# A change to a kernel

A Trainium2 kernel in Tile. Each change is traced through the code before it is run; then its result is given, and at the end why.

## The inputs

From the reference program:

~~~python
D_MODEL = 1024
BATCH = 1
SEQ = 1024
DEPTH = 1
HEAD_DIM = 64
GRID_W = 64
NA_HEADS = 8
NA_KH_MAX = 8
NA_KW = 16
NA_QCB = NA_KW
NA_SPAN = 2 * NA_KW
SW_HEADS = 8
SW_KV_HEADS = 2
SW_WINDOW = 128
SW_BLOCK = 128
T5_BUCKETS = 32
T5_MAX_DIST = 128
FFN_HIDDEN = -(-8 * D_MODEL // (3 * 256)) * 256
A_W = NA_HEADS * HEAD_DIM
B_QW = SW_HEADS * HEAD_DIM
B_KVW = SW_KV_HEADS * HEAD_DIM
IN_WIDTHS = [A_W, A_W, A_W, B_QW, B_KVW, B_KVW, D_MODEL, D_MODEL]
IN_WIDTH = sum(IN_WIDTHS)
IN_SPLITS = list(np.cumsum(IN_WIDTHS)[:-1])
RMS_EPS = 1e-6
NEG_INF = -1e30
kernel_name = "hybrid_natten_swa_gated_encoder_block"
_drawn_inputs = setup_inputs
def setup_inputs(seed: int = 0) -> dict:
    key = jax.random.key(seed)
    ks = jax.random.split(key, 18)
    f32 = jnp.float32
    def w(k, shape, fan_in):
        return jax.random.normal(k, shape, f32) * fan_in ** -0.5
    def gain(k, shape):
        return 1.0 + 0.05 * jax.random.normal(k, shape, f32)
    return {
        "x": jax.random.normal(ks[0], (BATCH, SEQ, D_MODEL), f32),
        "norm_mix": gain(ks[1], (DEPTH, D_MODEL)),
        "w_in": w(ks[2], (DEPTH, D_MODEL, IN_WIDTH), D_MODEL),
        "q_norm_a": gain(ks[3], (DEPTH, HEAD_DIM)),
        "k_norm_a": gain(ks[4], (DEPTH, HEAD_DIM)),
        "rpb_a": 0.1 * jax.random.normal(ks[5], (DEPTH, 2 * NA_KH_MAX - 1, 2 * NA_KW - 1, NA_HEADS), f32),
        "q_norm_b": gain(ks[6], (DEPTH, HEAD_DIM)),
        "k_norm_b": gain(ks[7], (DEPTH, HEAD_DIM)),
        "sink_b": 1.0 + 0.5 * jax.random.normal(ks[8], (DEPTH, SW_HEADS), f32),
        "t5_table": 0.1 * jax.random.normal(ks[9], (T5_BUCKETS, SW_HEADS), f32),
        "w_branch_a": w(ks[10], (DEPTH, A_W, D_MODEL), A_W),
        "w_branch_b": w(ks[11], (DEPTH, B_QW, D_MODEL), B_QW),
        "w_out": w(ks[12], (DEPTH, D_MODEL, D_MODEL), D_MODEL),
        "norm_ffn": gain(ks[13], (DEPTH, D_MODEL)),
        "w_gate": w(ks[14], (DEPTH, D_MODEL, FFN_HIDDEN), D_MODEL),
        "w_up": w(ks[15], (DEPTH, D_MODEL, FFN_HIDDEN), D_MODEL),
        "w_down": w(ks[16], (DEPTH, FFN_HIDDEN, D_MODEL), FFN_HIDDEN),
    }
def setup_inputs(seed=0):
    import zlib
    import numpy as np
    out = dict(_drawn_inputs(seed))
    spreads = {}
    factors = {'norm_mix': 5.489,
     'q_norm_a': 8.0,
     'k_norm_a': 8.0,
     'rpb_a': 6.878,
     'q_norm_b': 8.0,
     'k_norm_b': 8.0,
     'sink_b': 8.0,
     't5_table': 8.0,
     'norm_ffn': 6.508}
    for name, (base, spread) in spreads.items():
        noise = np.random.default_rng([zlib.crc32(name.encode()), seed]).standard_normal(out[name].shape)
        drawn = base * np.exp(spread * noise) if base else spread * noise
        out[name] = __import__('jax').numpy.asarray(drawn.astype(out[name].dtype))
    for name, factor in factors.items():
        out[name] = (out[name] * factor).astype(out[name].dtype)
    return out
~~~

## The kernel

This version passes the check below. Parts that the changes do not touch are left out, as marked.

~~~python
from contextlib import ExitStack
import numpy as np
import concourse.bass as bass
import concourse.tile as tile
from concourse import mybir
from concourse.masks import make_identity
from concourse._compat import with_exitstack
F32 = mybir.dt.float32
F32R = mybir.dt.float32r
AF = mybir.ActivationFunctionType
ALU = mybir.AluOpType
AX = mybir.AxisListType
T = 1024
D = 1024
FFN = 2816
HD = 64
NEG = -1e30
EPS = 1e-6
@with_exitstack
def block_kernel(ctx, tc, x, xt, small, w_in, rpb, t5, w_ba, w_bb, w_out, w_gate, w_up, w_down,
                 onehot, swmask, namask, out):
    nc = tc.nc
    P = 128
    cst = ctx.enter_context(tc.tile_pool(name="cst", bufs=1))
    big = ctx.enter_context(tc.tile_pool(name="big", bufs=1))
    wp = ctx.enter_context(tc.tile_pool(name="wp", bufs=1))
    psp = ctx.enter_context(tc.tile_pool(name="psp", bufs=1, space=bass.MemoryType.PSUM))
    drp = ctx.enter_context(tc.tile_pool(name="drp", bufs=1, space=bass.MemoryType.DRAM))
    ctx.enter_context(tc.manual_schedule(engines={mybir.EngineType.PE}))
    BANKS = {"pj": 3, "s": 2, "t": 2, "o": 1}
    RING = ("pj", "pj", "s", "s", "t", "t", "pj", "o")
    def bank(tag, name):
        return psp.tile([P, 512], F32, tag=tag, name=name, bufs=BANKS[tag])
    def f(ap):
        return ap.bitcast(F32)
    def split(hi, lo, src, eng=None, scale=None):
        if scale is None:
            nc.scalar.copy(hi, src)
            (eng or nc.vector).tensor_tensor(lo, src, f(hi), ALU.subtract)
        else:
            nc.scalar.activation(hi, src, AF.Copy, scale=scale)
            nc.vector.scalar_tensor_tensor(lo, src, scale, f(hi), op0=ALU.mult, op1=ALU.subtract)
    NWU = 8
    def w_hi(name):
        return wp.tile([P, 512], F32R, tag="whi", name=name + "h", bufs=NWU)
    def w_lo(name):
        return wp.tile([P, 512], F32R, tag="wlo", name=name + "l", bufs=NWU)
    def w_stage(name):
        return wp.tile([P, 1024], F32, tag="wst", name=name + "s", bufs=2)
    def slot_u(nm, dt=F32):
        return big.tile([P, T], dt, tag="U", name=nm, bufs=8)
    def slot_v(nm, dt=F32):
        return big.tile([P, T], dt, tag="V", name=nm, bufs=8)
    def operand(tag, nm):
        z = big.tile([P, 2, 512], F32R, tag=tag, name=nm, bufs=16 if tag == "H" else 8)
        return z[:, 0, :], z[:, 1, :]
    def half_cols(h):
        return slice(h * 512, h * 512 + 512)
    def tok(t):
        return slice(t * P, (t + 1) * P)
    ident = cst.tile([P, P], F32, name="ident")
    make_identity(nc, ident)
    mhalf = cst.tile([P, 8], F32, name="mhalf")
    nc.gpsimd.memset(mhalf, -0.5)
    cols = cst.tile([P, 28], F32, name="cols")
    gmix = cols[:, 0:8]
# ... lines 67 to 70 left out
    def rsqrt_mean(dst, ss, n, width):
        nc.gpsimd.tensor_scalar(dst, ss, 1.0 / n, EPS, op0=ALU.mult, op1=ALU.add)
        nc.gpsimd.tensor_tensor(dst, dst, mhalf[:, :width], ALU.pow)
    ones = cst.tile([P, P], F32, name="ones")
# ... lines 75 to 78 left out
    rows_rs = cst.tile([P, 8], F32, name="rows_rs")
    rows_eps = cst.tile([P, 8], F32, name="rows_eps")
    wide_rs = [cst.tile([P, 512], F32, name=f"wide_rs{c}") for c in range(2)]
    def load_x(c, j, kk=None):
        r = slice(256 * j, 256 * j + 256) if kk is None else tok(2 * j + kk)
        dst = xts[c][j] if kk is None else xts[c][j][:, kk:kk + 1, :]
        nc.sync.dma_start(dst, xt[r, half_cols(c)].rearrange("(k p) t -> p k t", p=P))
    def feature(k, c):
        split(*h[k][c], xts[c][k // 2][:, k % 2, :], scale=gmix[:, k:k + 1])
    rows = {}
    def load_rows(t):
        rows[t] = slot_u(f"rows{t}")
        nc.sync.dma_start(rows[t], x[tok(t), :])
    def row_norm(c):
        d = slice(4 * c, 4 * c + 4)
        for t in range(4 * c, 4 * c + 4):
            nc.scalar.activation(rows[t], rows[t], AF.Square, accum_out=rows_rs[:, t:t + 1])
        nc.gpsimd.tensor_scalar(rows_rs[:, d], rows_rs[:, d], 1.0 / D, EPS, op0=ALU.mult, op1=ALU.add)
        nc.gpsimd.tensor_scalar(rows_eps[:, d], rows_rs[:, d], EPS, 1.0, op0=ALU.mult, op1=ALU.mult)
        nc.gpsimd.tensor_tensor(rows_rs[:, d], rows_rs[:, d], mhalf[:, 0:4], ALU.pow)
    def wide_norm(c, ps):
        dg = slot_u(f"diag{c}")[:, :512]
        for j in range(4):
            nc.vector.tensor_scalar_mul(dg[:, tok(j)], ident, rows_rs[:, 4 * c + j:4 * c + j + 1])
        for j in range(4):
            nc.tensor.matmul(ps[:, tok(j)], ones, dg[:, tok(j)], start=True, stop=True)
        nc.scalar.copy(wide_rs[c], ps)
    def load_small():
        nc.scalar.dma_start(cols, small)
        nc.vector.tensor_scalar_mul(nsink, nsink, -1.0)
        for b in "ab":
            nc.vector.tensor_scalar_mul(gq[b], gq[b], HD ** -0.5)
    warm = cst.tile([P, 1], F32, name="warm")
# ... lines 112 to 114 left out
    o_dram = drp.tile([8 * P, T], F32, name="o_dram")
    swe = drp.tile([8, 512], F32, name="swe")
    nae = drp.tile([64, 744], F32, name="nae")
    g_dram = drp.tile([32 * P, 512], F32, name="g_dram")
    y_dram = drp.tile([9 * P, 512], F32, name="y_dram")
    x1_dram = drp.tile([D, T], F32, name="x1_dram")
    f_dram = drp.tile([18 * P, 512], F32, name="f_dram")
    u_dram = drp.tile([77 * P, 512], F32, name="u_dram")
    vnat = drp.tile([2 * T, HD], F32, name="vnat")
    order = [("na", 0), ("sw", 0), ("na", 1), ("sw", 1), ("na", 2), ("na", 3)]
    def group_columns(kind, idx):
        if kind == "na":
            return ((128 * idx, 128), (512 + 128 * idx, 128), (1024 + 128 * idx, 128)), 2, 2
        return ((1536 + 256 * idx, 256), (2048 + 64 * idx, 64), (2176 + 64 * idx, 64)), 4, 1
    class GroupWeights:
        def __init__(self, gi, spare=()):
            self.gi, self.spare = gi, spare
            self.ranges = group_columns(*order[gi])[0]
            self.st, self.his, self.los = [], [], []
        def load(self, u):
            st = (self.spare[u - 2] if self.spare and u > 1 else w_stage(f"wg{self.gi}_{u}"))[:, :768]
            st = st.rearrange("p (k c) -> p k c", k=2)
            c0 = 0
            for off, w in self.ranges:
                nc.sync.dma_start(st[:, :, c0:c0 + w],
                                  w_in[0, u * 256:(u + 1) * 256, off:off + w].rearrange("(k p) c -> p k c", p=P))
                c0 += w
            self.st.append(st)
        def split(self, k):
            hi, lo = w_hi(f"wg{self.gi}_{k}"), w_lo(f"wg{self.gi}_{k}")
            split(hi[:, :384], lo[:, :384], self.st[k // 2][:, k % 2, :], nc.gpsimd if k % 2 and self.gi > 1 else nc.vector)
            self.his.append(hi)
            self.los.append(lo)
        def all(self):
            for u in range(4):
                self.load(u)
                self.split(2 * u)
                self.split(2 * u + 1)
            return self
    groups = {}
    ready = set()
    att = {}
    def pop(pending):
        if pending:
            pending.pop(0)()
            if len(pending) == 1:
                pending.pop(0)()
    def projection(gi, weights, pending, after=None):
# ... lines 163 to 165 left out
        _, nq, nk = group_columns(kind, idx)
# ... lines 167 to 175 left out
        def layout(s0):
            sw = kind == "sw"
            def rev_put(z, own, oth, src, g):
                if sw:
                    def to(z, rows):
                        return z[rows, :].rearrange("p (b r h x) -> p b r h x", b=8, r=2, h=2)[:, :, :, 1 - s0 // 4, :]
                    src = src.rearrange("p (b r x) -> p b r x", b=8, r=2)[:, :, ::-1, ::-1]
                else:
                    def to(z, rows):
                        return z[rows, s0 * P:(s0 + 4) * P].rearrange("p (b x) -> p b x", b=4)
                    src = src.rearrange("p (b x) -> p b x", b=4)[:, :, ::-1]
                nc.scalar.activation(to(z, own), src, AF.Copy, scale=g)
                nc.vector.scalar_tensor_tensor(to(z, oth), src, g, f(to(z, own)), op0=ALU.mult, op1=ALU.subtract)
            def spot(tp, rows, j):
                return tp[rows, :].rearrange("p (r s c) -> p s r c", s=4, r=16)[:, j] if sw else tp[rows, tok(j)]
            def rows16(z):
                return z.rearrange("p (r x) -> p r x", r=16) if sw else z
            def put(z, rows):
                if not sw:
                    return z[rows, s0 * P:(s0 + 4) * P]
                return z[rows, :].rearrange("p (r h x) -> p r h x", r=16, h=2)[:, :, s0 // 4, :]
            def put_both(z, own, oth, src, g):
                nc.scalar.activation(put(z, own), rows16(src), AF.Copy, scale=g)
                nc.vector.scalar_tensor_tensor(put(z, oth), rows16(src), g, f(put(z, own)),
                                               op0=ALU.mult, op1=ALU.subtract)
            def pair(p_):
                tq = bank("pj", f"tq{gi}_{s0}_{p_}")
                for j in range(4):
                    nc.tensor.transpose(spot(tq, slice(0, P), j), qns[s0 + j][:, tok(p_)], ident)
                for e in range(2):
                    own, oth = slice(e * HD, e * HD + HD), slice(HD - e * HD, 2 * HD - e * HD)
                    rev_put(q[2 * p_ + e], own, oth, tq[own, :], gq[b][own, :])
            def keys():
                tk = bank("pj" if gi else "o", f"tk{gi}_{s0}")
                for j in range(4):
                    nc.tensor.transpose(spot(tk, slice(0, nk * HD), j), qns[s0 + j][:, nq * HD:nqk], ident)
                for e in range(nk):
                    own, oth = slice(e * HD, e * HD + HD), slice(HD - e * HD, 2 * HD - e * HD)
                    put_both(k1[e], own, oth, tk[own, :], gk[b][own, :])
                    for c in ([slice(0, T)] if s0 and kind == "sw" else
                              [slice(s0 * P, s0 * P + 512)] if kind == "na" else []):
                        nc.sync.dma_start(f(k2[e][oth, c]), f(k1[e][own, c]))
                        nc.sync.dma_start(f(k2[e][own, c]), f(k1[e][oth, c]))
            def done():
                if s0 == 4:
                    if late_v:
                        split(v[0][:, :, 0, :], v[0][:, :, 1, :], late_v.pop())
                    ready.add(gi)
            return [keys] + [lambda p_=p_: pair(p_) for p_ in range(nq // 2)] + [done]
        def multiply(ps, t, k):
            lh, ll = (z[:, tok(t % 4)] for z in h[k][t // 4])
            nc.tensor.matmul(ps[:, :384], lh, his[k][:, :384], start=(k == 0), stop=False)
            nc.tensor.matmul(ps[:, :384], lh, los[k][:, :384], start=False, stop=False)
            nc.tensor.matmul(ps[:, :384], ll, his[k][:, :384], start=False, stop=(k == 7))
        def finish(tiles):
            norms = {}
            for t, ps in tiles:
                ss = norms[t] = ap.tile([P, 8], F32, tag="ss", name=f"ss{gi}_{t}", bufs=4)
                qn = ap.tile([P, 320], F32, tag="qn", name=f"qn{gi}_{t}", bufs=5)
# ... lines 235 to 241 left out
            for t, ps in tiles:
# ... lines 243 to 249 left out
                else:
                    vs = ap.tile([P, HD], F32, tag="vs", name=f"vs{gi}_{t}", bufs=2)
# ... lines 252 to 284 left out
        for t in range(8):
            ps = bank("pj", f"pj{gi}_{t}")
            for k in range(8):
# ... lines 288 to 292 left out
                if after and t == 7 and k:
                    after.split(k - 1)
                    if k in (2, 4):
                        after.load(k // 2 + 1)
                if gi == 1 and t in (2, 3) and k == 7:
                    wide_norm(t - 2, bank("pj", f"wide{t}"))
                yield 0.489
            pending += finish([(t, ps)])
            if after and t == 7:
                after.split(7)
    def load_units(nm, src, n):
        st = w_stage(nm).rearrange("p (k c) -> p k c", c=P)
        nc.sync.dma_start(st[:, :n, :], src.rearrange("(k p) c -> p k c", p=P))
        blocks = []
        for u in range(n // 4):
            hi, lo = w_hi(f"{nm}_{u}"), w_lo(f"{nm}_{u}")
            split(hi, lo, st[:, 4 * u:4 * u + 4, :].rearrange("p k c -> p (k c)"))
            blocks += [(hi[:, tok(kk)], lo[:, tok(kk)]) for kk in range(4)]
        return blocks
    def product(ps, blocks, moving):
        n = len(blocks)
        for k, ((wh, wl), (mh, ml)) in enumerate(zip(blocks, moving)):
            nc.tensor.matmul(ps, wh, mh, start=(k == 0), stop=False)
            nc.tensor.matmul(ps, wh, ml, start=False, stop=False)
            nc.tensor.matmul(ps, wl, mh, start=False, stop=(k == n - 1))
            yield 0.648
    def run(gen):
        for _ in gen:
            pass
    def gate_weights(br, d):
        off = (2304, 3328)[br] + d * P
        return load_units(f"wg{br}{d}", w_in[0, :, off:off + P], 8)
    def gate_rows(d, br, half):
        row = (4 * d + 2 * br + half) * P
        return g_dram[row:row + P, :]
    def plain_gate(d, br, wg, step=None):
        for half in range(2):
            pg = bank("pj", f"pg{d}_{br}_{half}")
            for k, cost in enumerate(product(pg, wg, [h[k][half] for k in range(8)])):
                if step:
                    step(half, k)
                yield cost
            raw = wp.tile([P, 512], F32, tag=("whi", "wlo")[half], name=f"graw{d}_{br}_{half}", bufs=NWU)
            nc.vector.tensor_mul(raw, pg, wide_rs[half])
            nc.sync.dma_start(gate_rows(d, br, half), raw)
    def filler(pending):
        for gi in range(1, len(order)):
            for i, cost in enumerate(projection(gi, weights[gi], pending, weights.get(gi + 1))):
                if gi == len(order) - 1 and i == 58:
                    wg = gate_weights(1, 0)
                yield cost
        todo = [(0, 1), (1, 1), (0, 0), (1, 0)]
        for i, (d, br) in enumerate(todo[:3]):
            def step(half, k):
                if (half, k) == (0, 7):
                    step.next = gate_weights(*todo[i + 1][::-1])
                if (half, k) in ((0, 6), (1, 3), (2, 1)):
                    pop(pending)
            yield from plain_gate(d, br, wg, step)
            wg = step.next
        last_gate.append(wg)
    last_gate = []
    pending = []
    spare = {0: [slot_u("wst2"), slot_u("wst3")], 1: [slot_v("wst4"), slot_v("wst5")]}
    weights = {gi: GroupWeights(gi, spare.get(gi, ())) for gi in range(len(order))}
    idle = bank("o", "idle")
    for i in range(26):
        nc.tensor.transpose(idle[:, tok(i % 4)], ident, ident)
    with tc.tile_pool(name="at", bufs=1) as ap:
        att["pool"] = ap
        def window_table():
            oh = ap.tile([P, 512], F32, tag="bias", name="oh", bufs=2)
            swm = ap.tile([P, 512], F32, tag="bias", name="swm", bufs=2)
            t5s = ap.tile([P, 8], F32, name="t5s")
            nc.scalar.dma_start(oh[:32, :], onehot)
            nc.scalar.dma_start(swm[:8, :], swmask)
            nc.scalar.dma_start(t5s[:32, :], t5)
            yield
            pe = bank("t", "pswe")
            nc.tensor.matmul(pe[:8, :], t5s[:32, :8], oh[:32, :], start=True, stop=True)
            nc.vector.tensor_add(swm[:8, :], pe[:8, :], swm[:8, :])
            nc.sync.dma_start(swe, swm[:8, :])
        def load_tables():
            for h in range(8):
                src = rpb[h:h + 1, :, :]
                nc.sync.dma_start(nae[8 * h:8 * h + 8, :].rearrange("p (a b) -> p a b", b=24),
                                  bass.AP(src.tensor, src.offset, [[1, 8], [31, 31], [1, 24]]))
        def load_bias(hd):
            kind, h = hd["kind"], hd["h"]
            bt = hd["table"] = ap.tile([P, 768], F32, tag="bias", name=f"b{kind}{h}", bufs=2)
            if kind == "sw":
                src = swe[h:h + 1, 0:384]
                nc.sync.dma_start(bt[:, :384], bass.AP(src.tensor, src.offset, [[1, P], [1, 384]]))
                return
            hd["raw"] = ap.tile([P, 384], F32, tag="braw", name=f"br{kind}{h}", bufs=1)
            src = nae[8 * h:8 * h + 1, 0:384]
            nc.sync.dma_start(hd["raw"], bass.AP(src.tensor, src.offset, [[24, 16], [744, 8], [1, 384]]))
            nc.sync.dma_start(bt, namask)
        def bias_table(hd):
            bt = hd["table"]
            if hd["kind"] == "sw":
                return lambda qb: bt[:, 128:384] if qb == 0 else (bt[:, 0:256] if qb == 7 else bt[:, 0:384])
            v = hd["raw"].rearrange("p (a d b) -> p d a b", a=16, d=3)
            for o in (0, 384):
                ins = nc.vector.tensor_add(
                    bt[:, o:o + 384].rearrange("p (d a b) -> p d a b", d=3, a=16), v,
                    bt[:, o:o + 384].rearrange("p (d a b) -> p d a b", d=3, a=16))
                if hd is not heads[0]:
                    tc.keep_in_program_order(ins)
            return lambda qb: bt[:, 512:768] if qb == 0 else (bt[:, 384:640] if qb == 7 else bt[:, 0:384])
# ... lines 403 to 408 left out
        def scores(hd, qb):
# ... lines 410 to 418 left out
            E = ap.tile([P, 388], F32, tag="E", name="E" + nm_, bufs=5)
            nm = ap.tile([P, 2], F32, tag="nm", name="nm" + nm_, bufs=5)
# ... lines 421 to 432 left out
        def flip(hd, kb):
# ... lines 434 to 440 left out
            ph = ap.tile([P, 384], F32R, tag="ph", name="ph" + nm_, bufs=4)
            pl = ap.tile([P, 384], F32R, tag="pl", name="pl" + nm_, bufs=4)
# ... lines 443 to 445 left out
        def store_half(hd, half):
            gi, e = hd["gi"], hd["hl"] % 2
            pair = (gi, hd["hl"] // 2)
            if pair not in of_tiles:
                of_tiles[pair] = ap.tile([P, T], F32, tag="of", name=f"of{gi}_{hd['hl']}", bufs=1)
            of = of_tiles[pair]
            own, oth = slice(e * HD, e * HD + HD), slice(HD - e * HD, 2 * HD - e * HD)
            O = hd["O"][half]
# ... lines 454 to 483 left out
        def fill(target):
            done_chunks[0] = max(done_chunks[0], target)
            while done_chunks[1] < done_chunks[0]:
                if next(fill_it, None) is None:
                    done_chunks[1] = 1 << 30
                done_chunks[1] += 1
# ... lines 490 to 492 left out
        LT, LP = 3, 5
# ... lines 494 to 521 left out
        for i, _ in enumerate(projection(0, weights[0], pending, weights[1])):
            if i == 31:
                run(table)
        plan = []
        due = [64 * gi + (26 if gi == 0 else 18 if order[gi][0] == "sw" else 12) for gi in range(len(order))]
        n_fill = 64 * (len(order) - 1) + 48
        due.append(n_fill)
        for gi, (kind, _) in enumerate(order):
            m = 8 * group_columns(*order[gi])[1]
            lo, hi = due[gi], due[gi + 1]
            span = m - 2 if gi < len(order) - 1 else m + LP
            plan += [lo + (hi - lo) * min(1.0, (i + 1) / span) for i in range(m)]
        plan += [plan[-1] + (n_fill - plan[-1]) * (i + 1) / LP for i in range(LP)]
        for g in range(n + LP):
            before = plan[g - 1] if g else due[0]
            if g < n:
                hd, qb = steps[g]
                while hd["gi"] not in ready:
                    fill(done_chunks[1] + 1)
                if g == 0:
                    hd["bias"] = bias_table(hd)
                    opening.close()
                scores(hd, qb)
                if qb == 1 and g + 8 < n:
                    load_bias(steps[g + 8][0])
                if qb == 6 and g + 2 < n:
                    steps[g + 2][0]["bias"] = bias_table(steps[g + 2][0])
            fill((before + plan[g]) / 2)
            if 0 <= g - LP < n:
                values(*blocks[g - LP])
            fill(before + (plan[g] - before) * 0.75)
            if 0 <= g - LT < n:
                flip(*blocks[g - LT])
            fill(plan[g])
        fill(1e9)
    ORDER = (1, 5, 6, 2, 7, 3, 4)
    FIRST = (1, 2, 5, 6, 7, 3, 4)
    LAST2 = (1, 5, 6, 7, 3, 2, 4)
    hp = ctx.enter_context(tc.tile_pool(name="hp", bufs=1, reuse_waits="tile"))
    LO, HI = half_cols(0), half_cols(1)
    def scratch(nm):
        return hp.tile([P, 512], F32, tag="S", name=nm, bufs=2)
    def weight_sum(nm):
        return hp.tile([P, 512], F32, tag="ws", name=nm, bufs=6)
    def scratch2(nm):
        return hp.tile([P, 1024], F32, tag="e4", name=nm, bufs=6)
    def w_stage2(nm):
        return hp.tile([P, 1024], F32, tag="wf", name=nm, bufs=2)
    def halves(z):
        return z[:, LO], z[:, HI]
    def two(z, n=4):
        z = z[:, :2 * n * P].rearrange("p (j a c) -> p a j c", a=2, c=P)
        return [z[:, 0], z[:, 1]]
    def in_turn(*gens):
        gens = list(gens)
        while gens:
            gens = [g for g in gens if next(g, gens) is not gens]
    def bank_sets():
        return [{b: bank(RING[4 * i + n], f"bank{b}{i}") for n, b in enumerate("XYVZ")} for i in range(2)]
    class Seven:
        turn = 0
        def __init__(self, nm, a, n, mv, sets):
            self.nm, self.n, self.mv = nm, n, mv
            self.banks = sets[Seven.turn % 2]
            Seven.turn += 1
            (a11, a12), (a21, a22) = a
            s = [None] + [weight_sum(f"s{i}{nm}")[:, :n * P].rearrange("p (j c) -> p j c", c=P) for i in range(1, 5)]
            self.sums = [(s[1], a21, a22, ALU.add), (s[2], a11, s[1], ALU.subtract), (s[3], a21, a11, ALU.subtract),
                         (s[4], a12, s[2], ALU.add)]
            self.src = {1: a11, 2: a12, 3: s[4], 4: a22, 5: s[1], 6: s[2], 7: s[3]}
            self.parts = {}
        def add_up(self):
            while self.sums:
                nc.vector.tensor_tensor(*self.sums.pop(0))
        def prepare(self, p):
            if p not in self.parts:
                if p not in (1, 2, 4):
                    self.add_up()
                hi, lo = self.parts[p] = w_hi(f"{self.nm}_{p}"), w_lo(f"{self.nm}_{p}")
                split(*(z[:, :self.n * P].rearrange("p (j c) -> p j c", c=P) for z in (hi, lo)), self.src[p])
            return self.parts[p]
        def step(self, p):
            hi, lo = self.prepare(p)
            if "clean" not in self.banks:
                self.banks["clean"] = True
                bh = self.mv[p][0][0]
                for b in "YZ":
                    nc.tensor.matmul(self.banks[b], bh[:, :P], bh, start=True, stop=True)
            z = {1: "X", 2: "X", 5: "V", 6: "Y", 3: "Y"}.get(p, "Z")
            ps = self.banks[z]
            for j in range(self.n):
                bh, bl = self.mv[p][j]
                first, end = j == 0 and p in (1, 5), j == self.n - 1
                nc.tensor.matmul(ps, hi[:, tok(j)], bh, start=first, stop=False, skip_group_check=True)
                nc.tensor.matmul(ps, hi[:, tok(j)], bl, start=False, stop=False, skip_group_check=True)
                nc.tensor.matmul(ps, lo[:, tok(j)], bh, start=False, stop=end, skip_group_check=True)
            if p in (1, 6):
                nc.scalar.copy(self.banks["Y" if p == 1 else "Z"], ps)
    class TokenSums(dict):
        def __init__(self, nm, b11, b12, b22, ga=None, gb=None):
            t1, self.t2 = halves(scratch2(f"ta{nm}"))
            t3, self.t4 = halves(scratch2(f"tb{nm}"))
            self.gb, t2 = gb, self.t2
            self.update({1: (b11, ga), 5: (t1, ga), 6: (t2, None), 7: (t3, None)})
            nc.vector.tensor_tensor(t1, b12, b11, ALU.subtract)
            if ga is None:
                self[3] = (b22, None)
                nc.vector.tensor_tensor(t2, t1, b22, ALU.subtract)
                nc.vector.tensor_tensor(t3, b12, b22, ALU.subtract)
            else:
                g22 = scratch(f"g22{nm}")
                self[3] = (g22, None)
                nc.scalar.activation(g22, b22, AF.Copy, scale=gb)
                nc.vector.scalar_tensor_tensor(t2, t1, ga, g22, op0=ALU.mult, op1=ALU.subtract)
                nc.vector.scalar_tensor_tensor(t3, b12, ga, g22, op0=ALU.mult, op1=ALU.subtract)
        def rest(self, b21):
            self.update({2: (b21, self.gb), 4: (self.t4, None)})
            if self.gb is None:
                nc.vector.tensor_tensor(self.t4, b21, self.t2, ALU.add)
            else:
                nc.vector.scalar_tensor_tensor(self.t4, b21, self.gb, self.t2, op0=ALU.mult, op1=ALU.add)
            return self
    def dma(dst, src):
        tc.keep_in_program_order(nc.sync.dma_start(dst, src))
    mv = {1: [h[2 * j][0] for j in range(4)], 2: [h[2 * j + 1][0] for j in range(4)],
          3: [h[2 * j + 1][1] for j in range(4)]}
    for p, tag in ((5, "U"), (6, "U"), (7, "V"), (4, "V")):
        mv[p] = [operand(tag, f"hs{p}_{j}") for j in range(4)]
    def gate_loads(d):
        st = [w_stage(f"ga{d}"), w_stage2(f"gb{d}")]
        for br in range(2):
            off = (2304, 3328)[br] + d * P
            dma(st[br].rearrange("p (k c) -> p k c", c=P),
                w_in[0, :, off:off + P].rearrange("(k p) c -> p k c", p=P))
        return Seven(f"g{d}", [two(z) for z in st], 4, mv, sets)
    def gate_pair(d, order, then={}):
        s = pairs[d]
        ga, gb, p5 = scratch2(f"go{d}_0"), scratch2(f"go{d}_1"), scratch2(f"gp{d}")
        x, y, v, z = (s.banks[b] for b in "XYVZ")
        def out(br, half, dst, src):
            nc.vector.tensor_mul(dst, src, wide_rs[half])
            dma(gate_rows(d, br, half), dst)
        for p in order:
            s.step(p)
            if p == 2:
                out(0, 0, ga[:, LO], x)
            elif p == 5:
                nc.scalar.copy(p5[:, LO], v)
            elif p == 7:
                nc.vector.tensor_add(p5[:, HI], z, p5[:, LO])
                out(1, 1, gb[:, HI], p5[:, HI])
            elif p == 3:
                nc.vector.tensor_add(ga[:, HI], y, p5[:, LO])
                out(0, 1, ga[:, HI], ga[:, HI])
            elif p == 4:
                out(1, 0, gb[:, LO], z)
            then.get(p, lambda: None)()
            yield
    sets = bank_sets()
    pairs = {d: gate_loads(d) for d in (2, 3)}
    xs = {}
    def load_pair(j):
        xs[j] = scratch2(f"xe{j}"), scratch2(f"xo{j}")
        for a, z in enumerate(xs[j]):
            dma(z, xt[tok(2 * j + a), :])
    load_pair(0)
    for p in (1, 2):
        for d in (2, 3):
            pairs[d].prepare(p)
    for j in range(4):
        (b11, b12), (b21, b22) = (halves(z) for z in xs[j])
        t = TokenSums(f"h{j}", b11, b12, b22, gmix[:, 2 * j:2 * j + 1], gmix[:, 2 * j + 1:2 * j + 2]).rest(b21)
        if j < 3:
            load_pair(j + 1)
        for p in (5, 6, 7, 4):
            split(*mv[p][j], t[p][0], scale=t[p][1])
    run(plain_gate(1, 0, last_gate[0]))
    o_rows = {}
    def load_o(r0, half):
        for r in range(r0, r0 + 4):
            o_rows[r, half] = hi, lo = operand("H", f"o{r}_{half}")
            dma(f(lo), o_dram[tok(r), half_cols(half)])
            split(hi, lo, f(lo))
    wb, sgs = {}, {}
    def load_branch(d):
        st = w_stage(f"wb{d}")
        for br in (1, 0):
            dma(st[:, half_cols(br)].rearrange("p (k c) -> p k c", c=P),
                (w_ba, w_bb)[br][0, :, tok(d)].rearrange("(k p) c -> p k c", p=P))
        for br in (1, 0):
            hi, lo = w_hi(f"wb{br}{d}"), w_lo(f"wb{br}{d}")
            split(hi, lo, st[:, half_cols(br)])
            wb[d, br] = [(hi[:, tok(k)], lo[:, tok(k)]) for k in range(4)]
    def load_sg(d, half):
        z = sgs[d, half] = w_stage2(f"sg{d}_{half}")
        for br in (1, 0):
            dma(z[:, half_cols(br)], gate_rows(d, br, half))
    def prefetch(d):
        pairs[d] = gate_loads(d)
    in_turn(gate_pair(2, FIRST, {5: lambda: prefetch(4)}), gate_pair(3, FIRST))
    for d in range(4, 7):
        run(gate_pair(d, ORDER, {5: lambda: prefetch(d + 1)} | ({6: lambda: load_o(4, 0)} if d == 6 else {})))
    def behind_two():
        load_o(0, 0)
        load_o(4, 1)
    run(gate_pair(7, (1, 5, 6, 2, 3, 7, 4),
                  {5: lambda: load_branch(0), 6: lambda: load_sg(0, 0), 2: behind_two, 3: lambda: load_o(0, 1),
                   7: lambda: load_branch(1)}))
    sets = bank_sets()
    my = {}
    for p, tag in ((1, "U"), (5, "U"), (6, "V"), (2, "V")):
        my[p] = [None] * 4
    def out_loads(i):
        st = [w_stage(f"wo{i}_0"), w_stage2(f"wo{i}_1")]
        for a in range(2):
            dma(st[a].rearrange("p (k c) -> p k c", c=P),
                w_out[0, :, tok(2 * i + a)].rearrange("(k p) c -> p k c", p=P))
        return Seven(f"o{i}", [two(z) for z in st], 4, my, sets)
    turns = [(2 * j + e, half) for j in range(4) for half in range(2) for e in range(2)]
    y = {}
    for n, (d, half) in enumerate(turns):
        j, c = d // 2, half_cols(half)
        if half == 0:
            y[d] = scratch2(f"y{d}")
        if n + 1 < len(turns):
            load_sg(*turns[n + 1])
        both = sgs[d, half]
        nc.scalar.activation(both, both, AF.Sigmoid)
        for br in (1, 0):
            pb = bank(RING[(2 * n + 1 - br) % 8], f"pb{d}_{br}_{half}")
            sg = both[:, half_cols(br)]
            run(product(pb, wb[d, br], [o_rows[4 * br + r, half] for r in range(4)]))
            if br:
                nc.vector.tensor_mul(y[d][:, c], pb, sg)
# ... lines 756 to 758 left out
        if half == 0:
# ... lines 760 to 762 left out
            if j < 3:
                load_branch(d + 2)
            elif d == 7:
                my[7], my[3] = ([operand("H", f"y{p}_{i}") for i in range(4)] for p in (7, 3))
                for m, q in enumerate((7, 3)):
                    for i in range(3):
                        hi, lo = my[q][i]
                        row = (3 * m + i) * P
                        dma(f(lo), y_dram[row:row + P, :])
                        split(hi, lo, f(lo))
        elif d % 2:
            (b11, b12), (b21, b22) = halves(y[d - 1]), halves(y[d])
            t = TokenSums(f"y{j}", b11, b12, b22).rest(b21)
            for p in (5, 6):
                my[p][j] = operand("U" if p == 5 else "V", f"y{p}_{j}")
                split(*my[p][j], t[p][0])
            for m, p in enumerate((7, 3, 4)):
                row = (3 * m + j) * P
                if j < 3:
                    dma(y_dram[row:row + P, :], t[p][0])
        if n == len(turns) - 2:
            loads = out_loads(0)
    my[4] = [operand("H", f"y4_{j}") for j in range(4)]
    for q in (7, 3, 4):
        for i in range(4) if q == 4 else (3,):
            hi, lo = my[q][i]
            if i < 3:
                row = (6 + i) * P
                dma(f(lo), y_dram[row:row + P, :])
            split(hi, lo, f(lo) if i < 3 else t[q][0])
    NF = FFN // P
    hid = {}
    def prefetch_ffn(i):
        st = [w_stage(f"wg{i}_"), w_stage2(f"wu{i}_")]
        for t, w in zip(st, (w_gate, w_up)):
            dma(t.rearrange("p (k c) -> p k c", c=P), w[0, :, tok(i)].rearrange("(k p) c -> p k c", p=P))
        hid[i] = Seven(f"f{i}", [two(z) for z in st], 4, mx, sets)
    mx = {1: [operand("H", f"f1_{j}") for j in range(4)]}
    r = {}
    def out_row(i, a):
        r[i, a] = scratch2(f"r{i}_{a}")
        dma(r[i, a], xt[tok(2 * i + a), :])
    for a in range(2):
        out_row(0, a)
    both_sums = scratch2("sums")
    raw_t = {}
    pairs = {0: loads}
    BACK = (5, 6, 7, 3, 2, 4)
    def feed(n, j):
        hi, lo = mx[BACK[n]][j]
        src, scale = raw_t[j][BACK[n]]
        if j < 3:
            row = (3 * n + j) * P
            dma(f(lo), f_dram[row:row + P, :])
            src = f(lo)
        split(hi, lo, src, scale=scale)
    def out_pair(i, order, then={}):
        s = pairs[i]
        ra = r[i, 0], r[i, 1]
        x, y, v, z = (s.banks[b] for b in "XYVZ")
        ga, gb = (gffn[:, 2 * i + a:2 * i + a + 1] for a in range(2))
        def done(a, half, bank_):
            c = half_cols(half)
            nc.vector.tensor_add(ra[a][:, c], bank_, ra[a][:, c])
            dma(x1_dram[tok(2 * i + a), c], ra[a][:, c])
        def squares(a, half):
            c = half_cols(half)
            if i or (a, half) not in ((0, 0), (1, 1)):
                sq = scratch(f"sq{i}_{a}_{half}")
                nc.scalar.activation(sq, ra[a][:, c], AF.Square)
                nc.vector.tensor_add(both_sums[:, c], both_sums[:, c], sq)
            else:
                nc.scalar.activation(both_sums[:, c], ra[a][:, c], AF.Square)
# ... lines 836 to 865 left out
    def prefetch_out(i):
        pairs[i] = out_loads(i)
    def first_feeds():
        for n in range(4):
            mx[BACK[n]] = [operand("UUVV"[n], f"f{BACK[n]}_{j}") for j in range(4)]
            for j in range(3):
                feed(n, j)
    for i in range(3):
        out_pair(i, ORDER if i else FIRST, {6: lambda: prefetch_out(i + 1)})
    out_pair(3, ORDER, {6: lambda: prefetch_ffn(0), 2: lambda: (first_feeds(), prefetch_ffn(1))})
    mv = mx
    for n in (4, 5):
        mx[BACK[n]] = [operand("H", f"f{BACK[n]}_{j}") for j in range(4)]
# ... lines 879 to 881 left out
    def ffn_norm(half, ss):
        for j in range(4):
            nc.tensor.matmul(ss[:, j:j + 1], both_sums[:, tok(4 * half + j)], ones[:, 0:1], start=True, stop=True)
        rs = hp.tile([P, 4], F32, tag="rs", name=f"rs{half}", bufs=2)
        nc.vector.tensor_scalar(rs, ss[:, 0:4], 1.0 / D, EPS, op0=ALU.mult, op1=ALU.add)
        nc.gpsimd.tensor_tensor(rs, rs, mhalf[:, 0:4], ALU.pow)
        dg = scratch(f"dg{half}")
        for j in range(4):
            nc.vector.tensor_scalar_mul(dg[:, tok(j)], ident, rs[:, j:j + 1])
        return dg
    def spread_norm(half, dg, rb):
        for j in range(4):
            nc.tensor.matmul(rb[:, tok(j)], ones, dg[:, tok(j)], start=True, stop=True)
        nc.scalar.copy(rsb[half], rb)
    def gated(dst, src, half):
        nc.vector.tensor_mul(dst, src, rsb[half])
        nc.scalar.activation(dst, dst, AF.Silu)
        nc.vector.tensor_mul(dst, dst, rsb[half])
    us = {}
    def hidden(i, order=ORDER, ahead=1):
        s = hid[i]
        sg_lo, sg_hi = halves(scratch2(f"sg{i}"))
        p5, c22 = halves(scratch2(f"p5{i}"))
        y, z, v = (s.banks[b] for b in "YZV")
        for p in order:
            s.step(p)
            if p == 2:
                gated(sg_lo, s.banks["X"], 0)
            elif p == 5:
                nc.scalar.copy(p5, v)
            elif p == 7:
                nc.vector.tensor_add(c22, z, p5)
            elif p == 3:
                nc.vector.tensor_add(sg_hi, y, p5)
                gated(sg_hi, sg_hi, 1)
            elif p == 4:
                u = us[i] = big.tile([P, T], F32, tag="H", name=f"uT{i}", bufs=16)
                nc.vector.tensor_mul(u[:, LO], z, sg_lo)
                nc.vector.tensor_mul(u[:, HI], c22, sg_hi)
                if i % 2:
                    keep(i // 2, us[i - 1], u)
            if p == order[2] and 1 < i + ahead < NF and i + ahead not in hid:
                prefetch_ffn(i + ahead)
            yield p
    def keep(k, u0, u1):
        (b11, b12), (b21, b22) = halves(u0), halves(u1)
        t = TokenSums(f"u{k}", b11, b12, b22).rest(b21)
        for n, p in enumerate(ORDER):
            row = (7 * k + n) * P
            nc.sync.dma_start(u_dram[row:row + P, :], t[p][0])
    ga, gb = (hidden(i, LAST2) for i in range(2))
    for g in (ga, gb, ga, gb, ga, gb):
        next(g)
    dg = [ffn_norm(half, sets[half]["V"]) for half in range(2)]
    next(ga)
    next(gb)
    for half in range(2):
        spread_norm(half, dg[half], sets[half]["V"])
    in_turn(ga, gb)
    for i in range(2, NF - 2):
        run(hidden(i))
    prefetch_ffn(NF - 1)
    in_turn(*(hidden(i) for i in (NF - 2, NF - 1)))
    acc = [big.tile([P, T], F32, tag="H", name=f"acc{m}", bufs=16) if m < 4 else scratch2(f"acc{m}")
           for m in range(8)]
    for m in range(8):
        dma(acc[m], x1_dram[tok(m), :])
    for ch, (k0, n) in enumerate(((0, 4), (4, 4), (8, 3))):
        for q, p in enumerate(ORDER):
            for j in range(n):
                hi, lo = mv[p][j]
                row = (7 * (k0 + j) + q) * P
                nc.sync.dma_start(f(lo), u_dram[row:row + P, :])
                split(hi, lo, f(lo))
        def down(i):
            st = w_stage(f"wda{ch}{i}"), w_stage2(f"wdb{ch}{i}")
            src = w_down[0, 2 * k0 * P:2 * (k0 + n) * P, 2 * i * P:2 * (i + 1) * P]
            src = src.rearrange("(j a p) c -> a p j c", a=2, p=P)
            for a in range(2):
                nc.sync.dma_start(st[a][:, :256 * n].rearrange("p (j c) -> p j c", c=256), src[a])
            ks = [t[:, :256 * n].rearrange("p (j c) -> p j c", c=256) for t in st]
            s = Seven(f"d{ch}{i}", [[z[:, :, tok(r)] for z in ks] for r in range(2)], n, mv, sets)
            for p in ORDER:
                s.step(p)
                for z, m, h in {2: ("X00",), 5: ("V01", "V11"), 7: ("Z11",), 3: ("Y01",), 4: ("Z10",)}.get(p, ()):
                    m, c = 2 * i + int(m), half_cols(int(h))
                    nc.vector.tensor_add(acc[m][:, c], s.banks[z], acc[m][:, c])
                    if ch == 2 and p != 5:
                        nc.sync.dma_start(out[tok(m), c], acc[m][:, c])
                yield
        for i in (0, 2):
            in_turn(down(i), down(i + 1))
def _shape_constants():
    i = np.arange(511)
# ... lines 976 to 987 left out
    tiles = []
# ... lines 989 to 994 left out
    return onehot, swmask, np.ascontiguousarray(np.concatenate(tiles, axis=1)[::-1])
_INS = ["x", "xt", "small", "w_in", "rpb_a", "t5_table", "w_branch_a", "w_branch_b", "w_out",
        "w_gate", "w_up", "w_down"]
def _small(inputs):
    parts = [np.asarray(inputs["norm_mix"])[0].reshape(8, 128).T]
    for name in ("q_norm_a", "k_norm_a", "q_norm_b", "k_norm_b"):
        parts.append(np.tile(np.asarray(inputs[name])[0], 2)[:, None])
    parts.append(np.broadcast_to(np.asarray(inputs["sink_b"]), (128, 8)))
    parts.append(np.asarray(inputs["norm_ffn"])[0].reshape(8, 128).T)
    return np.concatenate(parts, axis=1)
def kernel(**inputs):
# ... lines 1006 to 1009 left out
    def add(name, a):
        a = np.ascontiguousarray(a)
        arrays[f"in_{name}_dram"] = a
        args.append(nc.dram_tensor(f"in_{name}_dram", a.shape, mybir.dt.from_np(a.dtype), kind="ExternalInput").ap())
# ... lines 1014 to 1026 left out
    args.append(nc.dram_tensor("out_0_dram", (D, T), F32, kind="ExternalOutput").ap())
# ... lines 1028 to 1033 left out
~~~

## The check

Each version is built for the chip and then run in the instruction-level simulator with its race detector on. The run must end, and the outputs must be finite and agree with the reference within bounds. A version can fail by a data race, a semaphore race, a deadlock, NaN or inf, wrong values, a read of memory that it has not written, or a refusal by the build. The simulator fills memory that was never written with NaN and refuses most reads of bytes that still belong to an earlier tile. Tile gives a tile its slot at its first write; tiles of one tag take their slots in the order in which the code first writes them, while other ready work may be reordered; a deadlock over slots is found when the kernel is built.

## Change 1, to the kernel above

~~~diff
--- before.py
+++ after.py
@@ -325,14 +325,15 @@
     def gate_rows(d, br, half):
         row = (4 * d + 2 * br + half) * P
         return g_dram[row:row + P, :]
-    def plain_gate(d, br, wg, step=None):
+    def plain_gate(d, br, wg, step=None, room=None):
         for half in range(2):
             pg = bank("pj", f"pg{d}_{br}_{half}")
             for k, cost in enumerate(product(pg, wg, [h[k][half] for k in range(8)])):
                 if step:
                     step(half, k)
                 yield cost
-            raw = wp.tile([P, 512], F32, tag=("whi", "wlo")[half], name=f"graw{d}_{br}_{half}", bufs=NWU)
+            nm = f"graw{d}_{br}_{half}"
+            raw = room(nm) if room else wp.tile([P, 512], F32, tag=("whi", "wlo")[half], name=nm, bufs=NWU)
             nc.vector.tensor_mul(raw, pg, wide_rs[half])
             nc.sync.dma_start(gate_rows(d, br, half), raw)
     def filler(pending):
@@ -556,6 +557,7 @@
         fill(1e9)
     ORDER = (1, 5, 6, 2, 7, 3, 4)
     FIRST = (1, 2, 5, 6, 7, 3, 4)
+    EARLY = (1, 2, 3, 5, 6, 7, 4)
     LAST2 = (1, 5, 6, 7, 3, 2, 4)
     hp = ctx.enter_context(tc.tile_pool(name="hp", bufs=1, reuse_waits="tile"))
     LO, HI = half_cols(0), half_cols(1)
@@ -580,8 +582,8 @@
         return [{b: bank(RING[4 * i + n], f"bank{b}{i}") for n, b in enumerate("XYVZ")} for i in range(2)]
     class Seven:
         turn = 0
-        def __init__(self, nm, a, n, mv, sets):
-            self.nm, self.n, self.mv = nm, n, mv
+        def __init__(self, nm, a, n, mv, sets, early=False):
+            self.nm, self.n, self.mv, self.early = nm, n, mv, early
             self.banks = sets[Seven.turn % 2]
             Seven.turn += 1
             (a11, a12), (a21, a22) = a
@@ -607,16 +609,16 @@
                 bh = self.mv[p][0][0]
                 for b in "YZ":
                     nc.tensor.matmul(self.banks[b], bh[:, :P], bh, start=True, stop=True)
-            z = {1: "X", 2: "X", 5: "V", 6: "Y", 3: "Y"}.get(p, "Z")
+            z = {1: "X", 2: "X", 5: "V", 6: "Z" if self.early else "Y", 3: "Y"}.get(p, "Z")
             ps = self.banks[z]
             for j in range(self.n):
                 bh, bl = self.mv[p][j]
-                first, end = j == 0 and p in (1, 5), j == self.n - 1
+                first, end = j == 0 and (p in (1, 5) or self.early and p == 3), j == self.n - 1
                 nc.tensor.matmul(ps, hi[:, tok(j)], bh, start=first, stop=False, skip_group_check=True)
                 nc.tensor.matmul(ps, hi[:, tok(j)], bl, start=False, stop=False, skip_group_check=True)
                 nc.tensor.matmul(ps, lo[:, tok(j)], bh, start=False, stop=end, skip_group_check=True)
-            if p in (1, 6):
-                nc.scalar.copy(self.banks["Y" if p == 1 else "Z"], ps)
+            if p == 1 or p == 6 and not self.early:
+                nc.scalar.copy(self.banks["Z" if self.early or p == 6 else "Y"], ps)
     class TokenSums(dict):
         def __init__(self, nm, b11, b12, b22, ga=None, gb=None):
             t1, self.t2 = halves(scratch2(f"ta{nm}"))
@@ -651,9 +653,9 @@
         st = [w_stage(f"ga{d}"), w_stage2(f"gb{d}")]
         for br in range(2):
             off = (2304, 3328)[br] + d * P
-            dma(st[br].rearrange("p (k c) -> p k c", c=P),
+            (nc.sync.dma_start if d < 4 else dma)(st[br].rearrange("p (k c) -> p k c", c=P),
                 w_in[0, :, off:off + P].rearrange("(k p) c -> p k c", p=P))
-        return Seven(f"g{d}", [two(z) for z in st], 4, mv, sets)
+        return Seven(f"g{d}", [two(z) for z in st], 4, mv, sets, early=d < 4)
     def gate_pair(d, order, then={}):
         s = pairs[d]
         ga, gb, p5 = scratch2(f"go{d}_0"), scratch2(f"go{d}_1"), scratch2(f"gp{d}")
@@ -667,10 +669,14 @@
                 out(0, 0, ga[:, LO], x)
             elif p == 5:
                 nc.scalar.copy(p5[:, LO], v)
+            elif p == 6 and s.early:
+                nc.vector.tensor_add(ga[:, HI], z, p5[:, LO])
+                nc.vector.tensor_add(ga[:, HI], y, ga[:, HI])
+                out(0, 1, ga[:, HI], ga[:, HI])
             elif p == 7:
                 nc.vector.tensor_add(p5[:, HI], z, p5[:, LO])
                 out(1, 1, gb[:, HI], p5[:, HI])
-            elif p == 3:
+            elif p == 3 and not s.early:
                 nc.vector.tensor_add(ga[:, HI], y, p5[:, LO])
                 out(0, 1, ga[:, HI], ga[:, HI])
             elif p == 4:
@@ -678,24 +684,44 @@
             then.get(p, lambda: None)()
             yield
     sets = bank_sets()
-    pairs = {d: gate_loads(d) for d in (2, 3)}
     xs = {}
-    def load_pair(j):
+    def load_pair(j, put=dma):
         xs[j] = scratch2(f"xe{j}"), scratch2(f"xo{j}")
         for a, z in enumerate(xs[j]):
-            dma(z, xt[tok(2 * j + a), :])
-    load_pair(0)
-    for p in (1, 2):
+            put(z, xt[tok(2 * j + a), :])
+    def row_sums(j):
+        (b11, b12), (b21, b22) = (halves(z) for z in xs[j])
+        ga, gb = (gmix[:, 2 * j + a:2 * j + a + 1] for a in range(2))
+        (h5, t1), (h6, t2), (h7, t3), (h4, t4) = (mv[p][j] for p in (5, 6, 7, 4))
+        g22 = scratch(f"g22h{j}")
+        nc.scalar.activation(g22, b22, AF.Copy, scale=gb)
+        nc.vector.tensor_tensor(f(t1), b12, b11, ALU.subtract)
+        nc.scalar.activation(h5, f(t1), AF.Copy, scale=ga)
+        nc.vector.scalar_tensor_tensor(f(t2), f(t1), ga, g22, op0=ALU.mult, op1=ALU.subtract)
+        nc.scalar.copy(h6, f(t2))
+        nc.vector.scalar_tensor_tensor(t1, f(t1), ga, f(h5), op0=ALU.mult, op1=ALU.subtract)
+        nc.vector.scalar_tensor_tensor(f(t3), b12, ga, g22, op0=ALU.mult, op1=ALU.subtract)
+        nc.scalar.copy(h7, f(t3))
+        nc.vector.scalar_tensor_tensor(f(t4), b21, gb, f(t2), op0=ALU.mult, op1=ALU.add)
+        nc.scalar.copy(h4, f(t4))
+        for hi, lo in ((h6, t2), (h7, t3), (h4, t4)):
+            nc.vector.tensor_tensor(lo, f(lo), f(hi), ALU.subtract)
+    load_pair(0, nc.sync.dma_start)
+    load_pair(1, nc.sync.dma_start)
+    pairs = {2: gate_loads(2)}
+    load_pair(2, nc.sync.dma_start)
+    pairs[3] = gate_loads(3)
+    row_sums(0)
+    for d in (2, 3):
+        pairs[d].prepare(1)
+    row_sums(1)
+    load_pair(3)
+    for p in (2, 3):
         for d in (2, 3):
             pairs[d].prepare(p)
-    for j in range(4):
-        (b11, b12), (b21, b22) = (halves(z) for z in xs[j])
-        t = TokenSums(f"h{j}", b11, b12, b22, gmix[:, 2 * j:2 * j + 1], gmix[:, 2 * j + 1:2 * j + 2]).rest(b21)
-        if j < 3:
-            load_pair(j + 1)
-        for p in (5, 6, 7, 4):
-            split(*mv[p][j], t[p][0], scale=t[p][1])
-    run(plain_gate(1, 0, last_gate[0]))
+    row_sums(2)
+    row_sums(3)
+    run(plain_gate(1, 0, last_gate[0], room=scratch))
     o_rows = {}
     def load_o(r0, half):
         for r in range(r0, r0 + 4):
@@ -718,12 +744,14 @@
             dma(z[:, half_cols(br)], gate_rows(d, br, half))
     def prefetch(d):
         pairs[d] = gate_loads(d)
-    in_turn(gate_pair(2, FIRST, {5: lambda: prefetch(4)}), gate_pair(3, FIRST))
+    in_turn(gate_pair(2, EARLY, {6: lambda: prefetch(4)}), gate_pair(3, EARLY))
     for d in range(4, 7):
         run(gate_pair(d, ORDER, {5: lambda: prefetch(d + 1)} | ({6: lambda: load_o(4, 0)} if d == 6 else {})))
     def behind_two():
         load_o(0, 0)
         load_o(4, 1)
+    for p in ORDER:
+        pairs[7].prepare(p)
     run(gate_pair(7, (1, 5, 6, 2, 3, 7, 4),
                   {5: lambda: load_branch(0), 6: lambda: load_sg(0, 0), 2: behind_two, 3: lambda: load_o(0, 1),
                    7: lambda: load_branch(1)}))
@@ -795,7 +823,8 @@
     def prefetch_ffn(i):
         st = [w_stage(f"wg{i}_"), w_stage2(f"wu{i}_")]
         for t, w in zip(st, (w_gate, w_up)):
-            dma(t.rearrange("p (k c) -> p k c", c=P), w[0, :, tok(i)].rearrange("(k p) c -> p k c", p=P))
+            (dma if i < 2 else nc.sync.dma_start)(t.rearrange("p (k c) -> p k c", c=P),
+                                                  w[0, :, tok(i)].rearrange("(k p) c -> p k c", p=P))
         hid[i] = Seven(f"f{i}", [two(z) for z in st], 4, mx, sets)
     mx = {1: [operand("H", f"f1_{j}") for j in range(4)]}
     r = {}
@@ -898,7 +927,7 @@
         nc.scalar.activation(dst, dst, AF.Silu)
         nc.vector.tensor_mul(dst, dst, rsb[half])
     us = {}
-    def hidden(i, order=ORDER, ahead=1):
+    def hidden(i, order=ORDER):
         s = hid[i]
         sg_lo, sg_hi = halves(scratch2(f"sg{i}"))
         p5, c22 = halves(scratch2(f"p5{i}"))
@@ -920,8 +949,10 @@
                 nc.vector.tensor_mul(u[:, HI], c22, sg_hi)
                 if i % 2:
                     keep(i // 2, us[i - 1], u)
-            if p == order[2] and 1 < i + ahead < NF and i + ahead not in hid:
-                prefetch_ffn(i + ahead)
+            if 0 < i < NF - 2 and p == order[2]:
+                prefetch_ffn(i + 1)
+            elif i == NF - 3 and p == order[5]:
+                prefetch_ffn(i + 2)
             yield p
     def keep(k, u0, u1):
         (b11, b12), (b21, b22) = halves(u0), halves(u1)
@@ -940,7 +971,6 @@
     in_turn(ga, gb)
     for i in range(2, NF - 2):
         run(hidden(i))
-    prefetch_ffn(NF - 1)
     in_turn(*(hidden(i) for i in (NF - 2, NF - 1)))
     acc = [big.tile([P, T], F32, tag="H", name=f"acc{m}", bufs=16) if m < 4 else scratch2(f"acc{m}")
            for m in range(8)]
~~~

### Trace

1. Hunks in order, without judgement.
- `plain_gate` gains `room`, so the raw tile comes from tag "whi"/"wlo" or from `room(nm)`.
- `EARLY = (1, 2, 3, 5, 6, 7, 4)` is new.
- `Seven` gains `early`: product 6 goes to bank Z, product 3 starts bank Y afresh, and the copy of product 1 goes to Z.
- `gate_loads` uses plain `nc.sync.dma_start` and sets `early` for d < 4; tags "wst", "wf", "ws".
- `gate_pair` gets an output at p == 6 when early.
- `load_pair` takes `put`. `row_sums` replaces `TokenSums` for h, writing `mv[5,6,7,4]` in place with scratch tag "S". Products 1, 2 and 3 are prepared ahead for d = 2, 3 (tags "whi", "wlo", "ws").
- `plain_gate(1, 0, ...)` uses `scratch`.
- `in_turn` uses `EARLY`, with the prefetch at 6. All parts of pair 7 are prepared ahead.
- `prefetch_ffn` is kept in order only for i < 2. The prefetches in `hidden` move.

2. Arithmetic of the early form. Old: Y = P1 + P6, copied to Z, then Y + P3 + P5 is the (0,1) output. New: X holds P1, which is copied to Z. Product 2 adds to X, Y = P3, V = P5, and Z gains P6. At 6, `ga[:, HI] = z + p5`, then `y` is added, giving P1 + P6 + P5 + P3. At 7, Z + P5 gives (1,1), and at 4 Z gives (1,0). P5 is copied into `p5[:, LO]` at step 5, before 6. The values agree with the old ones.

3. Does product 6 add onto the copied P1 in Z? The clean matmuls `for b in "YZ"` use `start=True` over 512 columns and set the bits. The Trainium skill's PSUM page states that ScalarE writes neither set nor clear those bits, so the matmuls of 6 without `first_mm` accumulate. Product 3's `first` clears only bank Y, another bank. This closes.

4. `row_sums`: for j = 0, `f(t1) = b12 - b11`, `h5 = ga*t1`, `t2 = ga*t1 - g22`, and only then is `t1` overwritten with `ga*t1 - h5`. The reader of the raw `t1` for `t2` stands before that overwrite in the code, and Tile tracks write-after-read. `t4 = gb*b21 + t2` reads the raw `t2` before the last loop turns `t2` into the low part. This matches `TokenSums(...).rest`, with the ga scale folded in. All operands are SBUF tiles starting at partition 0, so the quadrant warning does not apply.

5. "e4" has 6 slots. `load_pair(0..2)` writes six tiles; `load_pair(3)` follows `row_sums(0)`, whose reads free xe0 and xo0. Those reads need `mv` tiles of U and V plus one S tile, and nothing in them waits on pair 3. No trouble over "e4".

6. "ws" has `bufs=6`, and each `Seven` has four sums s1..s4. Slots go at first write, inside `add_up`. Formerly only products 1 and 2 were prepared ahead, and `if p not in (1, 2, 4): self.add_up()` skipped the sums for both. Now `for p in (2, 3): for d in (2, 3)` prepares product 3 for both pairs. By hand:
- `pairs[2].prepare(3)`: s1, s2, s3, s4 of pair 2 take slots 1 to 4. The split for 3 reads `src[3] = s[4]`, the last use of s4, so its slot comes free: 3 held.
- `pairs[3].prepare(3)`: s1, s2, s3 of pair 3 take three slots: 6 held.
- s4 of pair 3 needs a seventh.

7. Which of the six can be released before that write? From `self.src = {... 5: s[1], 6: s[2], 7: s[3]}`, each is still to be read by the split of product 5, 6 or 7. Those of pair 2 come in `gate_pair(2, EARLY)` at steps 5, 6 and 7, and those of pair 3 likewise. All stand later in the code than `pairs[3].prepare(3)`.

8. Could the split for product 5 of pair 2 run earlier, as other ready work? It writes `w_hi("g2_5")`, tag "whi". The code's order of first writes in that tag is g2_1, g3_1, g2_2, g3_2, g2_3, g3_3, g2_5. The tile g3_3 is written by `nc.scalar.copy(hi, src)` whose source is s4 of pair 3. Tiles of one tag are first written in code order, so g2_5 cannot be written before g3_3. The same holds for g2_6, g2_7, g3_5 and the rest.

9. The cycle therefore is:
- s4 of pair 3 waits for a "ws" slot.
- That slot waits for a split of product 5, 6 or 7.
- That split waits for its turn in "whi" behind g3_3.
- g3_3 waits for s4 of pair 3.

PE is in program order too, and `gate_pair(3)` at p == 3 stands before `gate_pair(2)` at p == 5. That gives no way out either.

10. Does the older order show the count to be read correctly? With `FIRST`, step 5 of pair 2 writes four sums and its split frees s1; pair 3 at 5 then writes s1, s2 and s3. Its s4 waits for pair 2's s2, freed by the split for 6. The split g3_5 reads only s1 of pair 3, so the "whi" order goes on: g2_5, g3_5, g2_6. Six slots sufficed because the waiting s4 was not the source of the next "whi" tile. The change makes it exactly that.

11. Remaining places.
- `plain_gate` with `scratch`: two S slots, with the g22 tiles read in `row_sums`; ordinary reuse.
- Preparing pair 7: seven "whi" tiles of eight, with pair 6's tiles freed by its steps; `load_branch(0)` comes after step 1 frees one. Its four sums fit in six.
- `hidden`, NF = 22: i = 1 prefetches 2; i = 10 prefetches 11; i = 19 prefetches 20 at `order[2]` and 21 at `order[5]`. All 22 are created once, in the same order, so `Seven.turn` parity stays.
- The plain DMA in `gate_loads` and `prefetch_ffn` drops only an ordering hint; the tile dependencies stay with Tile.

12. Weighing: the arithmetic, banks and indices hold. The one fault is the seven live "ws" tiles against `bufs=6`, closed into a cycle through the first-write order of "whi". It rests on printed lines and holds on every schedule. It is met when the kernel is built, before any value is computed. The forecast is a deadlock over slots.

Verdict before the run: it deadlocks (chance of passing: 8 in 100).

### Result

The version deadlocked.

~~~text
DeadlockException: Deadlock detected!
Tile s4g3_5569 (needed by I-5629, InstTensorTensor from kernel.py::597) is waiting for a slot of tag 'ws' of pool 'hp' (bufs=6); all of that tag's slots are held by s1g2_5554, s1g3_5566, s2g2_5555, s2g3_5567, s3g2_5556, s3g3_5568.
If the tiles on a line above must be live at the same time, raise bufs= for their tag or give some of them another tag.
  line 1058, in kernel: with tile.TileContext(nc, schedule_with_timeline_sim=True) as tc:
~~~

## Trying a fix

Steps 6 to 9 found this: `s4g3_5569` is the seventh "ws" tile, against `bufs=6`, and the six named holders, s1 to s3 of g2 and g3, feed splits queued behind g3_3. An early pair must need three slots; `a12` is spare once product 2 is split.

~~~diff
--- before.py
+++ after.py
@@ -588,5 +588,8 @@
             Seven.turn += 1
             (a11, a12), (a21, a22) = a
-            s = [None] + [weight_sum(f"s{i}{nm}")[:, :n * P].rearrange("p (j c) -> p j c", c=P) for i in range(1, 5)]
+            s = [None] + [weight_sum(f"s{i}{nm}")[:, :n * P].rearrange("p (j c) -> p j c", c=P)
+                          for i in range(1, 4 if early else 5)]
+            if early:
+                s.append(a12)
             self.sums = [(s[1], a21, a22, ALU.add), (s[2], a11, s[1], ALU.subtract), (s[3], a21, a11, ALU.subtract),
                          (s[4], a12, s[2], ALU.add)]
~~~

Both early pairs now hold six "ws" tiles in all, so g3_3 can be written. The fourth sum overwrites `a12` elementwise after `prepare(2)` has read it, an order that Tile tracks. The stage in "wst" lives until the split for 3, before `prefetch(4)` needs it. In "whi" two last gate tiles and six prepared ones make eight, just enough. No space is added; a slot fault hidden further on remains the main risk. Chance of passing: 83 in 100.

The patched version was refused by the build.

~~~text
DOES NOT COMPILE: [INTERNAL_ERROR] [NCC_INLA001] Unhandled exception with message: === BIR verification failed ===
Reason: Instruction output is consumed by FP32r matmult I-5808 but is not rounded to FP32r
Instruction: I-5570
Opcode: TensorTensor
Instruction Source: (TensorTensor: I-5570)Source Kernel "kernel:"File "kernel.py",line 701
Output index: 0
Argument AP:
Access Pattern: [[1024,128],[1,512]]
Offset: 512
Memory Location: {hs5_0_5518}@SB<0,76160>(128x4096)#Internal DebugInfo: <hs5_0_5518||[128, 2, 512]>
[cut]
~~~

### A second try, on top of the first

The slot deadlock is gone, and a second fault that it hid now shows: the build refuses I-5570, a TensorTensor from line 701. Its output at offset 512 of `hs5_0_5518` is the low half of `mv[5][0]`, written by `nc.vector.tensor_tensor(f(t1), b12, b11, ALU.subtract)` in the added `row_sums`. The bitcast makes that output plain fp32 in a tile that the FP32r matmult I-5808 consumes, although a rounded low part overwrites it later. The writes to `f(t2)`, `f(t3)` and `f(t4)` make the same slip; the message is cut and names only the first. The raw sums need fp32 storage outside the operands, and rounding them there would lose their low parts. The quadrants of `xs[j]` serve without more slots: each sum can overwrite one whose raw value has had its last use.

~~~diff
--- before.py
+++ after.py
@@ -696,18 +696,12 @@
         (b11, b12), (b21, b22) = (halves(z) for z in xs[j])
         ga, gb = (gmix[:, 2 * j + a:2 * j + a + 1] for a in range(2))
-        (h5, t1), (h6, t2), (h7, t3), (h4, t4) = (mv[p][j] for p in (5, 6, 7, 4))
         g22 = scratch(f"g22h{j}")
         nc.scalar.activation(g22, b22, AF.Copy, scale=gb)
-        nc.vector.tensor_tensor(f(t1), b12, b11, ALU.subtract)
-        nc.scalar.activation(h5, f(t1), AF.Copy, scale=ga)
-        nc.vector.scalar_tensor_tensor(f(t2), f(t1), ga, g22, op0=ALU.mult, op1=ALU.subtract)
-        nc.scalar.copy(h6, f(t2))
-        nc.vector.scalar_tensor_tensor(t1, f(t1), ga, f(h5), op0=ALU.mult, op1=ALU.subtract)
-        nc.vector.scalar_tensor_tensor(f(t3), b12, ga, g22, op0=ALU.mult, op1=ALU.subtract)
-        nc.scalar.copy(h7, f(t3))
-        nc.vector.scalar_tensor_tensor(f(t4), b21, gb, f(t2), op0=ALU.mult, op1=ALU.add)
-        nc.scalar.copy(h4, f(t4))
-        for hi, lo in ((h6, t2), (h7, t3), (h4, t4)):
-            nc.vector.tensor_tensor(lo, f(lo), f(hi), ALU.subtract)
+        nc.vector.tensor_tensor(b11, b12, b11, ALU.subtract)
+        nc.vector.scalar_tensor_tensor(b22, b11, ga, g22, op0=ALU.mult, op1=ALU.subtract)
+        nc.vector.scalar_tensor_tensor(b12, b12, ga, g22, op0=ALU.mult, op1=ALU.subtract)
+        nc.vector.scalar_tensor_tensor(b21, b21, gb, b22, op0=ALU.mult, op1=ALU.add)
+        for p, z, scale in ((5, b11, ga), (6, b22, None), (7, b12, None), (4, b21, None)):
+            split(*mv[p][j], z, scale=scale)
     load_pair(0, nc.sync.dma_start)
     load_pair(1, nc.sync.dma_start)
~~~

Every compute write into these operands now comes from `split`, whose outputs are FP32r, and the sums keep full fp32 in "e4". The overwrites are elementwise on identical patterns and Tile orders them after the earlier reads. The tiles of `xs[0]` now live until their splits, so `load_pair(3)` waits for those, but the splits wait for nothing behind it. No slot or space is added. The remaining risk is a further build or race finding that the refusal hid. Chance of passing: 85 in 100.

The patched version passed the check.

The run confirms that both faults are gone and that the values stay within bounds; the patched version was not run on a chip, and no run tested a hunk alone. The two tries together cure them: the first the slot cycle, the second the unrounded writes. The second gives up the raw sums' place in the operands, and `xs[j]` and the stages holding `a12` stay live longer. "An early pair must need three slots" is too strong: a seventh "ws" slot would also meet that count, if space allows.

## Why change 1 failed

Two rules decide the case. Tiles of one tag are first written in code order, so a reader that would free a slot does not help when its own output tile stands behind the blocked one. Before the change `prepare` ran ahead for products 1 and 2, and `p not in (1, 2, 4)` skipped the sums for both, so no "ws" tile was live that early.

The second rule is the build's, and its message states it: an output that an FP32r matmult consumes has to be rounded to FP32r. A later rounded write over the same bytes does not excuse an earlier plain fp32 one by an instruction such as the TensorTensor I-5570. The old lines kept to this because `TokenSums` placed raw sums in "e4" scratch, and `split` then wrote both halves of each operand as FP32r. The passing kernel does write `f(lo)` in `load_o`, but by a DMA, and the build accepted that.

On a chip. The build stops while the instructions are being ordered, so no program exists and nothing reaches a chip.

The trace in hindsight. The forecast of a deadlock was right, for the right cause, and steps 6 to 9 decided it. Step 12's "The one fault" is false: `row_sums` held a second one, which the deadlock hid. Step 4 checked the values and the order of the reads and writes there, but not the dtype of the writes through `f(...)`.

Step 10 is false in "Its s4 waits for pair 2's s2, freed by the split for 6": under `FIRST` the split for g3_5 comes before g2_6 in "whi" order and is the last reader of pair 3's s1, so that slot comes free first. The step's contrast with product 3 survives.

Step 11's "drops only an ordering hint" was a guess about the builder. The patched version keeps those plain DMAs, the early bank scheme, the new load order of step 5 and pair 7's preparation, and passes with them. The sums of step 4 were moved into the quadrants of `xs[j]`, so their form in the operands never ran.

To carry over. When a change prepares a product earlier for two interleaved objects, count the live tiles of every tag its preparation writes, and check whether the readers that would free a slot stand behind the blocked write in another tag's first-write order. When a change moves raw values into the storage of an operand that an FP32r matmul consumes, check the dtype of every compute write there, not only of the last.
